# A change to a kernel

A Trainium2 kernel in Tile. Each change is traced through the code before it is run; then its result is given, and at the end why.

## The inputs

From the reference program:

~~~python
D_MODEL = 1024
BATCH = 1
SEQ = 256
DEPTH = 1
CONV_W = D_MODEL
CONV_K = 3
M_HEADS = 8
M_V = D_MODEL
M_DV = M_V // M_HEADS
M_DK = M_DV // 2
M_QK = M_HEADS * M_DK
QK_CONV_K = 4
CHUNK = 64
P_HEADS = 8
N_KEYS = 128
N_EXPERTS = N_KEYS * N_KEYS
P_TOPK = 16
P_DQ = 256
P_DKH = P_DQ // 2
P_BLOCK = 128
EPS = 1e-6
_IN_SIZES = (CONV_W, CONV_W, CONV_W, M_QK, M_QK, M_V, M_V, M_HEADS, M_HEADS, D_MODEL, D_MODEL)
IN_WIDTH = sum(_IN_SIZES)
SPLIT_IDX = tuple(int(s) for s in np.cumsum(_IN_SIZES)[:-1])
HEAD_DIM = 64
N_ATTN_HEADS = 8
ATTN_WIDTH = N_ATTN_HEADS * HEAD_DIM
LRU_WIDTH = D_MODEL - ATTN_WIDTH
N_LRU_BLOCKS = 8
LRU_BLOCK = LRU_WIDTH // N_LRU_BLOCKS
MIX_WIDTH = ATTN_WIDTH + LRU_WIDTH
IN_WIDTH_2 = 3 * ATTN_WIDTH + 2 * LRU_WIDTH
CONV_WIDTH = 4
LRU_C = 8.0
D_FF = 4 * D_MODEL
BLOCK_Q = 128
_drawn_inputs = setup_inputs
def setup_inputs(seed=0):
    out = dict(first_inputs(seed))
    for name, value in second_inputs(seed + 1).items():
        if name != "x":
            out[name + "_2"] = value
    return out
def setup_inputs(seed=0):
    import zlib
    import numpy as np
    out = dict(_drawn_inputs(seed))
    spreads = {}
    factors = {'norm1_pre': 2.814,
     'norm1_post': 3.609,
     'b_igate': 64.0,
     'mh_norm_w': 6.229,
     'norm2_post': 8.0,
     'norm1_g_2': 4.39,
     'conv_b_2': 6.39,
     'b_rg_2': 37.788,
     'b_ig_2': 31.492,
     'q_norm_g_2': 8.0,
     'k_norm_g_2': 8.0,
     'norm2_g_2': 9.342}
    for name, (base, spread) in spreads.items():
        noise = np.random.default_rng([zlib.crc32(name.encode()), seed]).standard_normal(out[name].shape)
        drawn = base * np.exp(spread * noise) if base else spread * noise
        out[name] = __import__('jax').numpy.asarray(drawn.astype(out[name].dtype))
    for name, factor in factors.items():
        out[name] = (out[name] * factor).astype(out[name].dtype)
    return out
~~~

## The kernel

This version passes the check below. Parts that the changes do not touch are left out, as marked.

~~~python
from contextlib import ExitStack
import numpy as np
import concourse.bass as bass
import concourse.tile as tile
from concourse import mybir
from concourse._compat import with_exitstack
F32 = mybir.dt.float32
F32R = mybir.dt.float32r
F16 = mybir.dt.float16
I32 = mybir.dt.int32
U32 = mybir.dt.uint32
AF = mybir.ActivationFunctionType
ALU = mybir.AluOpType
AX = mybir.AxisListType
PSUM = bass.MemoryType.PSUM
D, S, H, NE, TK = 1024, 256, 8, 128, 16
EPS = 1e-6
# ... lines 18 to 26 stand in the diff
F1 = 10
F3 = 2
LB = ('', ())
KO = 3
F2 = 10
KA = 0
KB = 2
NZ, NR, NW, ZR, NX, NY = (7, 1.7, 1.5, 50, 1.05, 1.05)
GROUPS = [(0, 1), (1, 2), (2, 4), (4, 8)]
RUNS = [(a, 16 // (lo + 1)) for lo, hi in GROUPS for a in range(lo, hi)]
NC50 = sum(n for _, n in RUNS) + 8
COLS = {}
_at = 0
for _n, _w in [("n1pre", 8), ("n1post", 8), ("n2pre", 8), ("n2post", 8), ("bada", 48), ("wca", 24), ("wcqk", 32),
               ("mhw", 8), ("n12", 8), ("n22", 8), ("wc2", 16), ("bc2", 4), ("brg", 4), ("big", 4), ("lam", 4),
               ("qg", 1), ("kg", 1), ("bif", 1), ("c", 8)]:
    COLS[_n] = (_at, _w)
    _at += _w
NCOL = _at
CST = {}
NCST = {}
for _t, _l in {"a": [("ident", 128), ("e2", 142), ("sel2", 16)], "b": [("mneg", 128), ("eh", 47), ("dup", 40), ("sel", 8)],
               "c": [("mneg2", 128), ("tri", 128)]}.items():
    _at = 0
    for _n, _w in _l:
        CST[_n] = (_t, _at, _w)
        _at += _w
    NCST[_t] = _at
def constants():
# ... lines 56 to 60 left out
    at("ident")[:] = np.eye(128)
# ... lines 62 to 73 left out
    i16 = np.repeat(np.arange(128), TB)[None, :].repeat(128, 0).astype(np.float16)
    start, size = np.zeros(16), np.zeros(16)
    start[1:8] = np.cumsum([n for _, n in RUNS])[:7]
    start[8:] = sum(n for _, n in RUNS) + np.arange(8)
    size[1:] = np.diff(start)
    pick = np.stack([start, size, np.arange(16)]).repeat(4, 1)[None].repeat(128, 0).astype(np.float16)
    return c, np.ascontiguousarray(i16), pick.reshape(128, 3 * 64)
class Banks:
# ... lines 82 to 84 left out
    def __getitem__(self, at):
        _, j, s = at
        return self.t[j // 2][:, j % 2, s]
@with_exitstack
def body(ctx: ExitStack, tc: tile.TileContext, a: dict):
    nc = tc.nc
    V, A, G, T, SY = nc.vector, nc.scalar, nc.gpsimd, nc.tensor, nc.sync
# ... lines 92 to 103 left out
    col = cp.tile([128, NCOL], F32, name="col")
    epsc = cp.tile([128, 1], F32, name="epsc")
    ones = cp.tile([128, 128], F32, name="ones")
    def C(n, i=None, w=128):
        t, o, ww = CST[n]
        return cst[t][:, o:o + ww] if i is None else cst[t][:, o + i * w:o + i * w + w]
    def K(n, j=0):
        o, _ = COLS[n]
        return col[:, o + j:o + j + 1]
    def KS(n):
        o, w = COLS[n]
        return col[:, o:o + w]
    def load(src):
        raw = sp.tile([128, 2048], F32, tag="raw", name="raw", bufs=3)
        d = SY.dma_start(out=raw, in_=src)
        if len(first) < 3:
            first.append(tc.keep_in_program_order(d))
        return raw
    first = []
    sps = [sp] * 3
    def split(raw, on=V, by=A):
        sps.append(sps.pop(0))
        n = sps.count(sps[0])
        wh = sps[0].tile([128, 1024], F32R, tag="wh", name="wh", bufs=n)
        wl = sps[0].tile([128, 1024], F32R, tag="wl", name="wl", bufs=n)
        by.copy(wh, raw) if by is A else by.tensor_copy(wh, raw)
        last = on.tensor_sub(wl, raw, wh)
        if on is V:
            low_part[:] = [last]
        return wh, wl
    low_part = []
    def chunks(src, blocks, ready=(), late={}, pool_=()):
        at = 0
        for b in blocks:
            raw = ready[b] if b < len(ready) else load(src[b])
            for i in range(2):
                half_ = raw[:, i * 1024:(i + 1) * 1024]
                by, ins = late.get(at, (A, None))
                with tc.issue_after(ins.ins) if ins else ExitStack():
                    made = split(half_, G if at in pool_ else V, by)
                at += 1
                yield made
    def mm3(ps, w, x, start=False, stop=False, skip=False):
        (wh, wl), (xh, xl) = w, x
        n = xl.shape[-1]
        T.matmul(ps, lhsT=wh, rhs=xh, start=start, stop=False, skip_group_check=skip)
        T.matmul(ps[:, :n], lhsT=wh, rhs=xl, start=False, stop=False, skip_group_check=skip)
        return T.matmul(ps, lhsT=wl, rhs=xh, start=False, stop=stop, skip_group_check=skip)
# ... lines 152 to 156 left out
    def wide(ws, out, ps_tile, xh, xl, scale=None):
        ps = [ps_tile() for _ in range(2)]
        for i in range(2):
            wh, wl = next(ws)
# ... lines 161 to 167 left out
        for t in range(2):
            if scale is None:
                o = out(t)
                A.copy(o, ps[t].rearrange("p (a n) -> p a n", n=o.shape[-1]))
            else:
                A.activation(out(t), ps[t], AF.Copy, scale=scale[:, t:t + 1])
    def gemms(pss, ws, xh, xl, n=256, at={}, outer=0):
        for k in range(8):
            for ps, (wh, wl) in zip(pss, ws):
# ... lines 177 to 180 left out
        def low(ps, wl, k):
            return T.matmul(ps, lhsT=wl[:, k * 128:(k + 1) * 128], rhs=xh[:, k, :n], start=False, stop=k == 7)
        for k in range(outer):
# ... lines 184 to 186 left out
            with tc.issue_after(last.ins) if k in at else ExitStack():
                for ps, (_, wl) in zip(pss, ws):
                    last = low(ps, wl, k)
        with tc.issue_after(last.ins):
            for ps, (_, wl) in zip(pss, ws):
                for k in range(outer, 8):
                    last = low(ps, wl, k)
# ... lines 194 to 200 left out
    def acc_tok(acc, *steps, first=False, last=False, then=lambda t, c: None):
        for t in range(2):
            ts_ = slice(t * 128, (t + 1) * 128)
            for c in range(2):
                cs = slice(c * 512, (c + 1) * 512)
                for n, ((wh, wl), (xh, xl)) in enumerate(steps):
                    T.matmul(acc[t][c], lhsT=xh[:, ts_], rhs=wh[:, cs], start=first and n == 0, stop=False)
                    T.matmul(acc[t][c], lhsT=xl[:, ts_], rhs=wh[:, cs], start=False, stop=False)
                    T.matmul(acc[t][c], lhsT=xh[:, ts_], rhs=wl[:, cs], start=False, stop=last and n == len(steps) - 1)
                then(t, c)
    def split_act(hi, lo, src, scale=None):
        if scale is None:
            A.copy(hi, src)
            V.tensor_sub(lo, src, hi)
        else:
            A.activation(hi, src, AF.Copy, scale=scale)
            V.scalar_tensor_tensor(out=lo, in0=src, scalar=scale, in1=hi.bitcast(F32), op0=ALU.mult, op1=ALU.subtract)
    def rsqrt(pool_, ss, scale, eps, n=128):
        s = sp.tile([128, 256], F32, tag="rs", name="rs", bufs=1)
        r = pool_.tile([128, 256], F32, tag="rr", name="rr", bufs=1)
        A.activation(s[:n], ss, AF.Sqrt, bias=eps, scale=scale)
        V.reciprocal(r[:n], s[:n])
        return r
    def table(name):
        tc.keep_in_program_order(A.preload_act_table_set(name))
    def presum(pool_, src, n=8, on=V):
        total = sp.tile([128, 256], F32, tag="rs", name="total", bufs=1)
        A.activation(total, src[:, 0, :], AF.Square)
        for j in range(1, n):
            sq = pool_.tile([128, 256], F32, tag="sq", name="sq", bufs=4)
            A.activation(sq, src[:, j, :], AF.Square)
# ... lines 232 to 234 left out
    def squares(pool_, ps, src, total, n=8):
        T.matmul(ps, lhsT=ones, rhs=total, start=True, stop=n == 8)
        for j in range(n, 8):
            sq = pool_.tile([128, 256], F32, tag="sq", name="sq", bufs=4)
            last = A.activation(sq, src[:, j, :], AF.Square)
            T.matmul(ps, lhsT=ones, rhs=sq, start=False, stop=j == 7)
        return last if n < 8 else None
    def sums(pool_, ps, src, total, n=8):
        last = None
        for j in range(n - 1 if n else 0, 8):
            sq = total
            if j >= n:
                sq = pool_.tile([128, 256], F32, tag="sq", name="sq", bufs=4)
                last = A.activation(sq, src[:, j, :], AF.Square)
            for t in range(2):
                mm = T.matmul(ps[:, 256 + t:257 + t], lhsT=sq[:, t * 128:(t + 1) * 128], rhs=ones[:, 0:1],
                              start=j == max(n - 1, 0) and t == 0, stop=j == 7, skip_group_check=True)
        return last, mm
    def fill(ps, n, after=None):
        with tc.issue_after(after.ins) if after else ExitStack():
            for _ in range(n):
                T.matmul(ps[:, :128], lhsT=ones, rhs=ones, start=True, stop=True)
    def norm(pool_, ps, spare=None, after=None, n=(0, 0)):
        c = pool_.tile([128, 4], F32, tag="rc", name="rc", bufs=1)
        root = A.activation(c[:, 0:2], ps[:, 256:258], AF.Sqrt, bias=epsc, scale=1.0 / D)
# ... lines 260 to 262 left out
        for t in range(2):
            mm = T.matmul(ps[:, t * 128:(t + 1) * 128], lhsT=c[:, 2 + t:3 + t].to_broadcast([128, 128]), rhs=C("ident"),
                          start=t == 0, stop=t == 1, skip_group_check=True)
# ... lines 266 to 268 left out
        return r, mm, root, inv, A.copy(r, ps[:, :256])
    def scaled(src, gain, hh, hl, j):
        A.activation(hh[:, j, :256], src[:, j, :], AF.Copy, scale=gain[:, j:j + 1])
        V.scalar_tensor_tensor(out=hl[:, j, :256], in0=src[:, j, :], scalar=gain[:, j:j + 1],
                               in1=hh[:, j, :256].bitcast(F32), op0=ALU.mult, op1=ALU.subtract)
    def biased(u, bias, hh, hl, j):
        A.activation(hh[:, j, :256], u, AF.Identity, bias=bias[:, j:j + 1])
        return V.scalar_tensor_tensor(out=hl[:, j, :256], in0=u, scalar=bias[:, j:j + 1], in1=hh[:, j, :256].bitcast(F32),
                               op0=ALU.add, op1=ALU.subtract)
    def modulated(pool_, src, r, gain, bias, hh, hl):
        for j in range(8):
            u = pool_.tile([128, 256], F32, tag="u", name="u", bufs=2)
            V.scalar_tensor_tensor(out=u, in0=src[:, j, :], scalar=gain[:, j:j + 1], in1=r, op0=ALU.mult, op1=ALU.mult)
            last = biased(u, bias, hh, hl, j)
        return last
    def norm_tokens(acc, yt, rt):
        def ended(t, c):
# ... lines 286 to 289 left out
            A.activation(rt[:, t, 3:4], rt[:, t, 2:3], AF.Sqrt, bias=epsc, scale=1.0 / D)
            V.reciprocal(rt[:, t, 4:5], rt[:, t, 3:4])
            A.activation(yt[:, t, 0:512], acc[t][0], AF.Copy, scale=rt[:, t, 4:5])
            V.tensor_scalar(out=yt[:, t, 512:1024], in0=acc[t][1], scalar1=rt[:, t, 4:5], scalar2=None, op0=ALU.mult)
        return ended
    def turn_and_add(yt, turned, gain, then, n):
        for t in range(2):
            ts_ = slice(t * 128, (t + 1) * 128)
            for j in range(8):
                T.transpose(turned[t][j // 4][:, j % 4 * 128:j % 4 * 128 + 128], yt[:, t, j * 128:(j + 1) * 128],
                            C("ident"))
            if t == 0:
                fill(mmt(), n)
            for j in range(8):
                V.scalar_tensor_tensor(out=x[:, j, ts_], in0=turned[t][j // 4][:, j % 4 * 128:j % 4 * 128 + 128],
                                       scalar=gain[:, j:j + 1], in1=x[:, j, ts_], op0=ALU.mult, op1=ALU.add)
# ... lines 306 to 308 left out
    def advance(gens, n=1):
        due[0] += n
        for _ in range(int(due[0])):
# ... lines 312 to 336 left out
    ada = cp.tile([128, 48], F32, name="ada")
    prm = cp.tile([128, 32], F32, name="prm")
    lru = cp.tile([128, 17], F32, name="lru")
    def lru_constants(pool_):
        lam = KS("lam")
        sv = pool_.tile([128, 8, 4], F32, name="sv")
        V.scalar_tensor_tensor(out=sv[:, 0, :], in0=lam, scalar=-1.0, in1=lam, op0=ALU.mult, op1=ALU.min)
# ... lines 344 to 355 left out
        V.tensor_scalar(out=sv[:, 7, :], in0=lam, scalar1=-1.0, scalar2=0.0, op0=ALU.mult, op1=ALU.max)
        V.scalar_tensor_tensor(out=sv[:, 7, :], in0=sv[:, 6, :], scalar=2.0, in1=sv[:, 7, :], op0=ALU.mult, op1=ALU.add)
        V.tensor_scalar_mul(lru[:, 0:4], sv[:, 7, :], 2.0)
        V.tensor_scalar_mul(lru[:, 13:17], sv[:, 7, :], -4.0)
        V.tensor_scalar_mul(lru[:, 4:8], KS("brg"), 0.5)
        V.tensor_scalar_mul(lru[:, 8:12], KS("big"), 0.5)
        V.tensor_mul(lru[:, 12:13], K("qg"), K("kg"))
        V.tensor_scalar_mul(lru[:, 12:13], lru[:, 12:13], 0.125)
    with ExitStack() as p1:
        f8 = pool("f8", stack=p1)
        m1 = pool("m1", stack=p1)
        sps.append(pool("sp1", stack=p1))
        crow = m1.tile([128, 1024], F32, name="crow")
        cc = m1.tile([128, 8], F32, name="ccol")
        tc.keep_in_program_order(SY.dma_start(out=cc, in_=a["c"]))
        A.dma_start(out=col, in_=a["cols"])
        A.dma_start(out=cst["a"], in_=a["ca"])
        def slot_of(name, slot, dt=F32):
            return f8.tile([128, 2080], dt, tag=f"s{slot}", name=name)
        def big(name, slot, dt=F32):
            return slot_of(name, slot, dt)[:, :2048].rearrange("p (j n) -> p j n", j=8)
        def product(raw, j):
            scr = m1.tile([128, 1024], F32, tag="adas", name="scr", bufs=1)
            return V.scalar_tensor_tensor(out=scr, in0=raw, scalar=0.5, in1=crow, op0=ALU.mult, op1=ALU.mult,
                                          accum_out=ada[:, j:j + 1])
        def adapt():
            for b in range(16):
                raw = m1.tile([128, 2048], F32, tag="araw", name="araw", bufs=2)
                SY.dma_start(out=raw, in_=a["wada"][8 + b])
                for i in range(2):
                    tc.keep_in_program_order(product(raw[:, i * 1024:(i + 1) * 1024], 16 + 2 * b + i))
                    yield
        bo, _ = COLS["bada"]
        def gains(at, w, out, one):
            V.tensor_add(out, ada[:, at:at + 8], col[:, bo + at:bo + at + 8])
            return V.scalar_tensor_tensor(out=out, in0=out, scalar=one, in1=w, op0=ALU.add, op1=ALU.mult)
        hh, hl = halves()
        pm = ExitStack()
        psl = pool("psl", PSUM, pm)
        def bank(tag, n=512):
            return psl.tile([128, 512], F32, tag=tag, name=tag, bufs=1)[:, :n]
# ... lines 397 to 405 stand in the diff
        A1, B1, one, half, cs, ct = (m1.tile([128, 8], F32, name=n) for n in ("A1", "B1", "one", "half", "cs", "ct"))
        rc = m1.tile([128, 4], F32, tag="rc", name="rc", bufs=1)
# ... lines 408 to 426 stand in the diff
        def load_c(e, _):
            A.activation(ct, cc, AF.Tanh, scale=0.5)
            V.scalar_tensor_tensor(out=cs, in0=ct, scalar=1.0, in1=cc, op0=ALU.add, op1=ALU.mult)
            V.tensor_scalar_add(one, col[:, bo + 8:bo + 16], 1.0)
            V.tensor_mul(one, one, KS("n1pre"))
# ... lines 432 to 451 stand in the diff
                A.activation(sq, x[:, j, :], AF.Square)
                plan(e + 1, sums_of, sq, j)
        def sums_of(sq, j):
            for t in range(2):
                T.matmul(aux[:, 256 + t:257 + t], lhsT=sq[:, t * 128:(t + 1) * 128], rhs=ones[:, 0:1],
                         start=j == 0 and t == 0, stop=j == 7, skip_group_check=True)
        def norm_of():
            A.activation(rc[:, 0:2], aux[:, 256:258], AF.Sqrt, bias=epsc, scale=1.0 / D)
            V.reciprocal(rc[:, 2:4], rc[:, 0:2])
            for t in range(2):
                T.matmul(aux[:, t * 128:(t + 1) * 128], lhsT=rc[:, 2 + t:3 + t].to_broadcast([128, 128]), rhs=C("ident"),
                         start=False, stop=t == 1, skip_group_check=True)
            A.copy(r1, aux[:, :256])
        def load_w(e, n):
            if n == 6:
                raws[3] = sp.tile([128, 2048], F32, tag="raw", name="raw", bufs=3)
            p = halfload(raws[n // 2], a["wqk"][n // 2], n % 2)
            if n < 4:
                sps.append(sps.pop(0))
                nb = sps.count(sps[0])
                wh, wl = (sps[0].tile([128, 1024], F32R, tag=t, name=t, bufs=nb) for t in ("wh", "wl"))
            else:
                t = f8.tile([128, 2080], F32R, tag=f"s{n - 2 if n < 7 else 9}", name="w4")
                wh, wl = t[:, :1024], t[:, 1024:2048]
            A.copy(wh, p)
            ws.append((wh, wl))
            plan(e + 1, lambda: V.tensor_sub(wl, p, wh.bitcast(F32)))
            if n < 7:
# ... lines 480 to 501 stand in the diff
        def normed_of(k):
# ... lines 503 to 513 stand in the diff
            A.activation(hh[:, k, :256], u[:, k, :], AF.Identity, bias=B1[:, k:k + 1])
            plan(len(ORD.split()) + 2, low_of, k)
        def low_of(k):
            V.scalar_tensor_tensor(out=hl[:, k, :256], in0=u[:, k, :], scalar=B1[:, k:k + 1],
                                   in1=hh[:, k, :256].bitcast(F32), op0=ALU.add, op1=ALU.subtract)
        ready_w, ready_s, ready_b = [], [], []
        def first_products(n, k):
            if n is None:
                ready_s.append(k)
                pairs = [(i, k) for i in ready_w]
            else:
                ready_w.append(n)
                pairs = [(n, i) for i in ready_s]
            for n, k in pairs:
                T.matmul(pss[n][:, :256], lhsT=ws[n][0][:, k * 128:(k + 1) * 128], rhs=xh[:, k, :256], start=k == 0,
                         stop=False, skip_group_check=True)
        def last_products(n, k):
            if n is None:
                ready_b.append(k)
                pairs = [(i, k) for i in low]
            else:
                low.append(n)
                pairs = [(n, i) for i in ready_b]
            for n, k in pairs:
                for w_, x_ in ((0, xl), (1, xh)):
# ... lines 539 to 545 stand in the diff
            for f, args in agenda[e]:
                f(*args)
        qz = big("qz", 2)
        G.memset(qz, 0.0)
        bg = []
        bg_ada = [adapt()]
        def later_gains():
            gains(16, KS("n1post"), prm[:, 0:8], 0.0)
            gains(32, KS("n2pre"), prm[:, 8:16], 1.0)
            V.tensor_add(prm[:, 16:24], ada[:, 24:32], col[:, bo + 24:bo + 32])
            return gains(40, KS("n2post"), prm[:, 24:32], 0.0)
        kk = big("kk", 3)
        def conv(src, taps, w, out, j):
            A.activation(out, src[:, 0:256], AF.Copy, scale=w(0, j))
            for i in range(1, taps):
                V.scalar_tensor_tensor(out=out, in0=src[:, i:i + 256], scalar=w(i, j), in1=out, op0=ALU.mult,
                                       op1=ALU.add)
        def unit_qk(ps, j):
            pad = m1.tile([128, 259], F32, tag="pad", name="pad", bufs=2)
            V.memset(pad[:, 0:3], 0.0)
            if j < 7:
                V.tensor_reduce(out=B1[:, j:j + 1], in_=ps[:, 256:258], axis=AX.X, op=ALU.add)
                V.tensor_mul(pad[:, 3:259], ps[:, :256], r1)
                A.activation(pad[:, 3:259], pad[:, 3:259], AF.Identity, bias=B1[:, j:j + 1])
            else:
                A.copy(pad[:, 3:259], ps)
            y = m1.tile([128, 256], F32, tag="cv", name="cv", bufs=2)
            conv(pad, 4, lambda i, j: K("wcqk", 8 * i + j), y, j)
            t = m1.tile([128, 256], F32, tag="cvt", name="cvt", bufs=2)
            A.activation(t, y, AF.Tanh, scale=0.5)
            if j < 4:
                for i in range(2):
                    s_ = slice(64 * i, 64 * i + 64)
                    V.scalar_tensor_tensor(out=qz[s_, 2 * j + i, :], in0=t[s_], scalar=1.0, in1=y[s_], op0=ALU.add,
                                           op1=ALU.mult)
            else:
                V.scalar_tensor_tensor(out=kk[:, j - 4, :], in0=t, scalar=1.0, in1=y, op0=ALU.add, op1=ALU.mult)
        floor = m1.tile([40, 256], F32, name="floor")
        negm = m1.tile([40, 256], F32R, name="negm")
        selr = m1.tile([40, 8], F32R, name="selr")
        def spread_row(row, h):
            ps = bct()
            T.matmul(ps, lhsT=selr[:, h:h + 1].to_broadcast([40, 128]), rhs=row, start=True, stop=True)
            return ps
        def parts(out, src, at):
            n = out.shape[0]
            A.copy(out, src)
            V.tensor_sub(out[at:], src[at:n], out[at:].bitcast(F32))
        acol = m1.tile([128, 2, 2, 8], F32, name="acol")
        rw = m1.tile([128, 5, 256], F32, name="rw")
        def gates(wif):
            wifh, wifl = (m1.tile([128, 8, 72], F32R, name=n) for n in ("wifh", "wifl"))
            A.copy(selr, C("sel")[:40])
            split_act(wifh, wifl, wif)
            pif = bank("num", 256)
            for k in range(8):
                mm3(pif[:72], (wifh[:, k, :], wifl[:, k, :]), (hh[:, k, :256], hl[:, k, :256]), start=k == 0, stop=k == 7)
            V.tensor_scalar(out=rw[:72, 0, :], in0=pif[:72], scalar1=K("bif")[:72], scalar2=None, op0=ALU.add)
            f = rw[64:72]
            V.scalar_tensor_tensor(out=f[:, 1, :], in0=f[:, 0, :], scalar=-1.0, in1=f[:, 0, :], op0=ALU.mult, op1=ALU.min)
            A.activation(f[:, 2, :], f[:, 1, :], AF.Exp)
            A.activation(f[:, 3, :], f[:, 2, :], AF.Ln, bias=1.0)
# ... lines 608 to 610 left out
            T.matmul(pf[:40], lhsT=C("dup")[64:72], rhs=f[:, 4, :], start=True, stop=True)
            g = rw[:40]
            V.tensor_copy(g[:, 1, :], pf[:40])
            onesr = ones[:40, 0:1].to_broadcast([40, 256])
            V.tensor_tensor_scan(out=g[:, 2, :], data0=onesr, data1=g[:, 1, :], initial=0.0, op0=ALU.mult, op1=ALU.add)
            V.tensor_sub(g[:, 3, :], g[:, 0, :], g[:, 2, :])
            V.tensor_tensor_scan(out=g[:, 4, :], data0=onesr, data1=g[:, 3, :], initial=0.0, op0=ALU.mult, op1=ALU.max)
            V.tensor_add(g[:, 1, :], g[:, 2, :], g[:, 4, :])
            A.activation(floor, g[:, 1, :], AF.Exp, scale=-1.0)
# ... lines 620 to 622 left out
            for t in range(2):
                T.transpose(pt[:, 8 * t:8 * t + 8], g[:8, 3, t * 128:(t + 1) * 128], C("ident")[:8, :8])
                T.transpose(pt[:, 16 + 8 * t:24 + 8 * t], floor[:8, t * 128:(t + 1) * 128], C("ident")[:8, :8])
            V.tensor_copy(acol, pt[:, :32].rearrange("p (i t h) -> p i t h", i=2, t=2))
        v = slot_of("v", 4).rearrange("p (t h n) -> p t h n", t=2, h=8)
        V.memset(v[:, :, :, 128:130], 1.0)
        cv = chunks(a["wv"], range(4), pool_=PV)
        cst["b"] = m1.tile([128, NCST["b"]], F32, name="cb")
        for t in ORD2.split():
            n = int(t[1])
            if t[0] == "l":
                wif = m1.tile([128, 8, 72], F32, name="wif")
                tc.keep_in_program_order(SY.dma_start(out=wif, in_=a["wif"].rearrange("p (k n) -> p k n", k=8)))
                SY.dma_start(out=cst["b"], in_=a["cb"])
            elif t[0] == "q":
                pss.append(mmt())
                gemm(pss[-1], ws[7], hh, hl)
            elif t[0] == "u":
                unit_qk(pss[n], n)
# ... lines 642 to 645 left out
        num_, sto = big("num", 5).rearrange("p (t j) n -> p t (j n)", t=2), big("sto", 9)
        dv = m1.tile([128, 4, 8, 2], F32, name="dv")
        def head(h):
            sc = bank("sc", 384)
            kj = kk[:, h // 2, :]
            T.matmul(sc[:, 0:256], lhsT=kj[:, 0:128], rhs=qz[:, h, :], start=True, stop=True)
            T.matmul(sc[:, 256:384], lhsT=kj[:, 128:256], rhs=qz[:, h, 128:256], start=True, stop=True)
            nb = spread_row(negm, h)
            yield
            w = m1.tile([128, 384], F32, tag="mw", name="mw", bufs=2)
            V.scalar_tensor_tensor(out=w[:, 0:128], in0=nb[:, 0:128], scalar=acol[:, 0, 0, h:h + 1], in1=C("mneg"),
                                   op0=ALU.add, op1=ALU.add)
            V.scalar_tensor_tensor(out=w[:, 256:384], in0=nb[:, 128:256], scalar=acol[:, 0, 1, h:h + 1], in1=C("mneg"),
                                   op0=ALU.add, op1=ALU.add)
            V.tensor_scalar(out=w[:, 128:256], in0=nb[:, 128:256], scalar1=acol[:, 0, 0, h:h + 1], scalar2=None,
                            op0=ALU.add)
            A.activation(w, w, AF.Exp)
            yield
            V.scalar_tensor_tensor(out=w, in0=sc, scalar=0.03125, in1=w, op0=ALU.mult, op1=ALU.mult)
            yield
            num = bank("num").rearrange("p (t n) -> p t n", t=2)
            for t, i in ((0, 0), (1, 0), (1, 1)):
                T.matmul(num[:, t, :130], lhsT=w[:, (t + i) * 128:(t + i + 1) * 128], rhs=v[:, i, h, :],
                         start=t == 0, stop=(t, i) != (1, 0), skip_group_check=True)
            yield
            d = dv[:, :, h, :]
            A.activation(d[:, 0, :], num[:, :, 128], AF.Abs)
            V.tensor_max(d[:, 0, :], d[:, 0, :], acol[:, 1, :, h])
            V.scalar_tensor_tensor(out=d[:, 0, :], in0=d[:, 0, :], scalar=EPS * 128.0, in1=d[:, 0, :], op0=ALU.mult,
                                   op1=ALU.mult)
            sq = m1.tile([128, 256], F32, tag="sq", name="sq", bufs=4)
            for t in range(2):
                A.activation(sq[:, :128], num[:, t, :128], AF.Square, accum_out=d[:, 1, t:t + 1])
            A.copy(num_[:, :, h * 128:(h + 1) * 128], num[:, :, :128])
# ... lines 680 to 686 left out
        for j in range(8):
            pc = mmt()
            gemm(pc, next(cw), hh, hl)
            cc = m1.tile([128, 256], F32, tag="cc", name="cc", bufs=2)
            A.copy(cc, pc)
# ... lines 692 to 694 left out
            pad = m1.tile([128, 259], F32, tag="pad", name="pad", bufs=2)
            V.memset(pad[:, 0:2], 0.0)
            V.tensor_mul(pad[:, 2:258], px, cc)
            y = m1.tile([128, 256], F32, tag="cv", name="cv", bufs=2)
# ... lines 699 to 704 left out
            if j in ORD3:
                unit_qk(pss[ORD3[j]], ORD3[j])
            advance(bg, 2)
            advance(bg_ada, 2)
        for j, w in enumerate(chunks(a["wo"], range(4))):
            ps = mmt()
            gemm(ps, w, hh, hl)
            A.activation(sto[:, j, :], ps, AF.Tanh, scale=0.5)
# ... lines 713 to 717 left out
        A.activation(dv[:, 2], dv[:, 2], AF.Sqrt, scale=4.0 / 128.0)
        V.reciprocal(dv[:, 3], dv[:, 2])
        tga, tgm = big("tga", 2), big("tgm", 3)
        for j, w in enumerate(chunks(a["wga"], range(4))):
            ps = mmt()
            gemm(ps, w, hh, hl)
            A.activation(tga[:, j, :], ps, AF.Tanh, scale=0.5)
            advance(bg_ada)
        ymh, yml = big("ymh", 4, F32R), big("yml", 8, F32R)
        def normed():
            for h in range(8):
                ps = bct()
                for t in range(2):
                    n = num_[:, t, h * 128:(h + 1) * 128]
                    A.activation(n, n, AF.Copy, scale=dv[:, 3, h, t:t + 1])
                    T.transpose(ps[:, t * 128:(t + 1) * 128], n, C("ident"))
                u = m1.tile([128, 256], F32, tag="u", name="u", bufs=2)
                V.scalar_tensor_tensor(out=u, in0=sto[:, h, :], scalar=1.0, in1=ps, op0=ALU.add, op1=ALU.mult)
# ... lines 736 to 738 left out
        for j, w in enumerate(chunks(a["wgm"], range(4))):
            ps = mmt()
            gemm(ps, w, hh, hl)
            last = A.activation(tgm[:, j, :], ps, AF.Tanh, scale=0.5)
# ... lines 743 to 784 left out
    with ExitStack() as p2:
# ... lines 786 to 793 left out
        pss = [mmt(258), gt()[:, :258], gt()[:, :258], mmt(258)]
        ss2 = pacc.tile([128, 512], F32, tag="acc0", name="ss2")[:, :258]
        r2 = []
        gemms(pss, wq, hh, hl, 258, at={KA: lambda: sums(m2, ss2, x, total2, 6)[1],
                                              KB: lambda: (r2.append(norm(m2, ss2)), r2[0][1])[1]}, outer=KO)
        r2 = r2[0][0]
        made = modulated(m2, x, r2, prm[:, 8:16], prm[:, 16:24], hh, hl)
        h2h, h2l = hh, hl
        io16 = m2.tile([128, 128, TB], F16, name="io16")
        A.dma_start(out=io16, in_=a["io16"].rearrange("p (i t) -> p i t", t=TB))
# ... lines 804 to 810 left out
        def z_chunk(i, w, ps=None):
            s_ = i // 32
            if s_ not in zt:
                zt[s_] = zq[s_ % 3].tile([128, 32, 256], F32, tag=f"z{s_ % 3}", name="z")
# ... lines 815 to 821 left out
        def route(t, hq, st):
            sc = st
# ... lines 824 to 899 left out
        A.dma_start(out=pick, in_=a["pick"].rearrange("p (c a h) -> p c a h", c=3, a=16))
# ... lines 901 to 905 left out
        A.dma_start(out=sk, in_=a["sk"].rearrange("p (h n) -> p h n", h=16))
# ... lines 907 to 1057 left out
    with ExitStack() as p3:
# ... lines 1059 to 1069 left out
        A.dma_start(out=cst["c"], in_=a["cc"])
        selr = m3.tile([104, 16, 64], F32R, name="selr")
        wg = m3.tile([128, 2, 4, 128], F32, name="wg")
        A.dma_start(out=wg, in_=a["wg"].rearrange("p (g j n) -> p g j n", g=2, j=4))
# ... lines 1074 to 1083 left out
        pss, ws = [mmt(), mmt(), pz.tile([128, 512], F32, tag="o", name="mm3", bufs=1)[:, :256],
# ... lines 1085 to 1091 left out
        V.tensor_scalar(out=e2, in0=ssx[:104], scalar1=EPS / D, scalar2=EPS * EPS, op0=ALU.mult, op1=ALU.add)
# ... lines 1093 to 1114 left out
        def row_norms():
            for j in range(8):
                row_sums(j)
            V.scalar_tensor_tensor(out=rr, in0=rows, scalar=1.0 / 64, in1=e2, op0=ALU.mult, op1=ALU.add)
            A.activation(rr, rr, AF.Sqrt)
            V.reciprocal(rr, rr)
            A.copy(selr, C("sel2")[:104, :, None].to_broadcast([104, 16, 64]))
            A.copy(rp_, rr)
# ... lines 1123 to 1129 left out
        def gates_of(*js):
# ... lines 1131 to 1136 left out
            for pg, j in zip(pgs, js):
                for g_, dst in ((0, tr), (1, ti_)):
                    A.activation(dst[:, j, :], pg[:, g_, :], AF.Tanh, scale=0.5,
                                 bias=lru[:, 4 + 4 * g_ + j:5 + 4 * g_ + j])
                A.activation(av[:, j, :], tr[:, j, :], AF.Exp, scale=lru[:, 13 + j:14 + j], bias=lru[:, 13 + j:14 + j])
                last = A.activation(tr[:, j, :], tr[:, j, :], AF.Tanh, scale=lru[:, j:j + 1], bias=lru[:, j:j + 1])
                V.scalar_tensor_tensor(out=u2[:, j, :], in0=ti_[:, j, :], scalar=1.0, in1=u2[:, j, :], op0=ALU.add,
                                       op1=ALU.mult)
                V.scalar_tensor_tensor(out=u2[:, j, :], in0=av[:, j, :], scalar=1.0, in1=u2[:, j, :], op0=ALU.add,
                                       op1=ALU.mult)
# ... lines 1147 to 1149 left out
        for j in range(4):
# ... lines 1151 to 1158 left out
            A.activation(u2[:, j, :], pad[:, 0:256], AF.Identity, scale=K("wc2", j), bias=K("bc2", j))
            for i in range(1, 4):
                V.scalar_tensor_tensor(out=u2[:, j, :], in0=pad[:, i:i + 256], scalar=K("wc2", 4 * i + j),
                                       in1=u2[:, j, :], op0=ALU.mult, op1=ALU.add)
        gl = big("gl", F32, 4)
        for j in range(4):
            ps = mmt()
            gemm(ps, next(cx), hh, hl)
            if j == 1:
                last = gates_of(2, 3)
                with tc.issue_after(last.ins):
                    last = A.activation(tr, tr, AF.Sqrt, scale=0.25)
            V.tensor_mul(gl[:, j, :], ps, r3)
            rb = spread_head(j)
            for i in range(2):
                s_ = slice(64 * i, 64 * i + 64)
                V.scalar_tensor_tensor(out=q2[s_, 2 * j + i, :], in0=qk[s_, j, :], scalar=lru[s_, 12:13],
                                       in1=rb[s_], op0=ALU.mult, op1=ALU.mult)
# ... lines 1177 to 1185 left out
        def recurrence():
            for j in range(4):
                V.tensor_mul(u2[:, j, :], u2[:, j, :], tr[:, j, :])
                V.tensor_tensor_scan(out=u2[:, j, :], data0=av[:, j, :], data1=u2[:, j, :], initial=0.0, op0=ALU.mult,
                                     op1=ALU.add)
# ... lines 1191 to 1193 left out
        def scores():
            for h in range(8):
# ... lines 1196 to 1201 left out
                V.tensor_tensor(out=zs[:, 0:3:2, :], in0=zc3[:, 0:3:2, :],
                                in1=C("mneg2")[:, None, :].to_broadcast([128, 2, 128]), op=ALU.add)
                A.copy(zs[:, 1, :], zc3[:, 1, :])
                A.activation(e, zs, AF.Abs)
                with tc.issue_after(last.ins):
                    A.activation(e, e, AF.Exp, scale=-1.0)
                    A.activation(e, e, AF.Ln, bias=1.0)
                V.scalar_tensor_tensor(out=e, in0=zs, scalar=0.0, in1=e, op0=ALU.max, op1=ALU.add)
                yield
        def attention():
            for h0 in range(0, 8, 2):
                Rs = [mmt(384).rearrange("p (c t) -> p c t", c=3) for _ in range(2)]
                for h, R in zip((h0, h0 + 1), Rs):
                    e = e8[:, h]
                    T.matmul(R[:, 0:2, :], lhsT=C("tri"), rhs=e[:, 0:2, :], start=True, stop=False)
                    T.matmul(R[:, 1, :], lhsT=ones, rhs=e[:, 2, :], start=False, stop=True)
                    T.matmul(R[:, 2, :], lhsT=C("tri"), rhs=e[:, 2, :], start=True, stop=True)
                for h, R in zip((h0, h0 + 1), Rs):
                    V.tensor_sub(zs8[:, h], zs8[:, h], R)
# ... lines 1221 to 1250 left out
        for j in range(8):
            V.tensor_add(x[:, j, :], x[:, j, :], acc[:, j, :])
            scaled(x, KS("n22"), hh, hl, j)
        acc = [[pacc.tile([128, 512], F32, tag=f"acc{2 * t + c}", name="acc") for c in range(2)] for t in range(2)]
        xt = zs8.rearrange("p h c t -> p (h c t)")[:, :2048].rearrange("p (t n) -> p t n", t=2)
        def turn(i):
            t, q = divmod(i, 4)
            pt = pz.tile([128, 512], F32, tag=("o", "zr")[i % 2], name="pt", bufs=1)
            for k in range(2):
                T.transpose(pt[:, k * 128:(k + 1) * 128], x[:, 2 * q + k, t * 128:(t + 1) * 128], C("ident"))
            A.copy(xt[:, t, q * 256:(q + 1) * 256], pt[:, :256])
        cu, cd = chunks(a["wup"], range(16)), chunks(a["wdn"], range(16))
        pss, ws = [mmt(), mmt(), pz.tile([128, 512], F32, tag="o", name="mm3", bufs=1)[:, :256],
                   pz.tile([128, 512], F32, tag="zr", name="mm4", bufs=1)[:, :256]], [next(cu) for _ in range(4)]
        fill(pss[3], F3)
        gemms(pss, ws, hh, hl)
        mid = []
        for n in range(32):
            if n < 4:
                ps = pss[n]
# ... lines 1271 to 1276 left out
            mid.append((m3.tile([128, 256], F32R, tag="mh", name="mh", bufs=3),
# ... lines 1278 to 1284 left out
            if n == 8:
# ... lines 1286 to 1288 left out
                V.tensor_scalar(out=r4, in0=ssx[:, 256:258], scalar1=1.0 / D, scalar2=EPS, op0=ALU.mult, op1=ALU.add)
# ... lines 1290 to 1292 left out
        def finish(t, c):
            for h in range(2):
                at = slice(c * 512 + h * 256, c * 512 + h * 256 + 256)
                V.scalar_tensor_tensor(out=xt[:, t, at], in0=acc[t][c][:, h * 256:h * 256 + 256], scalar=r4[:, t:t + 1],
                                       in1=xt[:, t, at], op0=ALU.mult, op1=ALU.add)
                if h or (t, c) == (1, 1):
                    at = slice(at.start if (t, c) == (1, 1) else c * 512, at.stop)
                    SY.dma_start(out=a["out"].rearrange("p (t n) -> p t n", t=2)[:, t, at], in_=xt[:, t, at])
        acc_tok(acc, *[(next(cd), mid[k]) for k in (30, 31)], last=True, then=finish)
def layout(x, c, w_ada, b_ada, norm1_pre, norm1_post, w_in, conv_a_w, conv_qk_w, b_igate, b_fgate, mh_norm_w,
           w_branch_a, w_branch_m, w_out, norm2_pre, norm2_post, peer_wq, peer_subkeys, peer_u, peer_v, norm1_g_2,
           w_in_2, conv_w_2, conv_b_2, w_rg_2, b_rg_2, w_ig_2, b_ig_2, lru_lambda_2, q_norm_g_2, k_norm_g_2, w_out_2,
           norm2_g_2, w_up_2, w_down_2):
    n = lambda v: np.asarray(v)
    ca = np.ascontiguousarray
    def feat(v):
        v = n(v).reshape(-1, 128)
        return v.T
    def colchunks(w, starts):
        w3 = w.reshape(8, 128, -1)
        blk = [np.stack([w3[:, :, s:s + 128] for s in starts[i:i + 2]], 0) for i in range(0, len(starts), 2)]
        return ca(np.stack(blk, 0).transpose(0, 3, 1, 2, 4)).reshape(len(blk), 128, 2048)
    def wide(w, c0, nb):
        w3 = w.reshape(8, 128, -1)[:, :, c0:c0 + 256 * nb].reshape(8, 128, nb, 256)
        return ca(w3.transpose(2, 1, 0, 3)).reshape(nb, 128, 2048)
    def rows(w):
        nb = w.shape[0] // 256
        return ca(w.reshape(nb, 2, 128, 1024).transpose(0, 2, 1, 3)).reshape(nb, 128, 2048)
    r = {}
# ... lines 1322 to 1329 stand in the diff
        cols[:, o:o + w] = v
    put("c", feat(c))
    put("n1pre", feat(norm1_pre)), put("n1post", feat(norm1_post))
    put("n2pre", feat(norm2_pre)), put("n2post", feat(norm2_post))
    put("bada", feat(b_ada)), put("wca", feat(conv_a_w)), put("wcqk", feat(conv_qk_w)), put("mhw", feat(mh_norm_w))
    put("n12", feat(norm1_g_2)), put("n22", feat(norm2_g_2)), put("wc2", feat(conv_w_2)), put("bc2", feat(conv_b_2))
    put("brg", feat(b_rg_2)), put("big", feat(b_ig_2)), put("lam", feat(lru_lambda_2))
    put("qg", np.concatenate([n(q_norm_g_2)[0]] * 2)[:, None]), put("kg", np.concatenate([n(k_norm_g_2)[0]] * 2)[:, None])
    o = COLS["bif"][0]
    cols[0:8, o], cols[32:40, o], cols[64:72, o] = n(b_igate)[0], n(b_igate)[0], n(b_fgate)[0]
    r["cols"] = cols
    w = n(w_in)[0]
    c128 = lambda s, k: [s + 128 * i for i in range(k)]
    r["wqk"] = colchunks(w, c128(3072, 8))
    r["wv"] = wide(w, 4096, 4)
    r["wcxb"] = colchunks(w, [s + 128 * j for j in range(8) for s in (0, 2048, 1024)])
    r["wo"] = colchunks(w, c128(5120, 8))
    wif = np.zeros((128, 8, 72), np.float32)
    w3 = w.reshape(8, 128, -1).transpose(1, 0, 2)
    wif[:, :, 0:8] = wif[:, :, 32:40] = w3[:, :, 6144:6152]
    wif[:, :, 64:72] = w3[:, :, 6152:6160]
    r["wif"] = wif.reshape(128, 576)
    r["wga"] = colchunks(w, c128(6160, 8))
    r["wgm"] = colchunks(w, c128(7184, 8))
    r["wba"] = colchunks(n(w_branch_a)[0], c128(0, 8))
    r["wbm"] = colchunks(n(w_branch_m)[0], c128(0, 8))
    r["wout"] = rows(n(w_out)[0])
    r["wq"] = colchunks(n(peer_wq)[0], c128(0, 16))
    r["sk"] = ca(n(peer_subkeys)[0].reshape(16, 128, 128).transpose(2, 0, 1)).reshape(128, 2048)
    u = n(peer_u)[0].reshape(128, 64, 2, 8, 128)
    r["uT"] = ca(u.transpose(1, 4, 2, 3, 0)).reshape(64, 128, 2048)
    r["ev"] = ca(n(peer_v)[0].reshape(128, 64, 2048).transpose(1, 0, 2))
    w = n(w_in_2)[0]
    r["wqk2"] = colchunks(w, c128(0, 8))
    r["wv2"] = wide(w, 1024, 2)
    r["wxg"] = colchunks(w, c128(1536, 8))
# ... lines 1366 to 1371 left out
    r["wg"] = wg.reshape(128, 1024)
    order = [4, 5, 6, 7, 0, 1, 2, 3]
    r["wout2"] = rows(n(w_out_2)[0].reshape(8, 128, 1024)[order].reshape(1024, 1024))
    r["wup"] = colchunks(n(w_up_2)[0], c128(0, 32))
# ... lines 1376 to 1379 left out
def kernel(**inputs):
# ... lines 1381 to 1394 left out
    o = r.results[0]["out_0_dram"].reshape(128, 2, 1024)
    return np.ascontiguousarray(o.transpose(1, 0, 2)).reshape(1, 256, 1024)
~~~

## The check

Each version is built for the chip and then run in the instruction-level simulator with its race detector on. The run must end, and the outputs must be finite and agree with the reference within bounds. A version can fail by a data race, a semaphore race, a deadlock, NaN or inf, wrong values, a read of memory that it has not written, or a refusal by the build. The simulator fills memory that was never written with NaN and refuses most reads of bytes that still belong to an earlier tile. Tile gives a tile its slot at its first write; tiles of one tag take their slots in the order in which the code first writes them, while other ready work may be reordered; a deadlock over slots is found when the kernel is built.

## Change 1, to the kernel above

~~~diff
--- before.py
+++ after.py
@@ -18,9 +18,9 @@
 NEG = -1e30
 GS = 2.0 ** 14
 TB = 8
-ORD = "C S0 X0 S1 X1 W0 S2 S3 W1 S4 W2 S5 W3 S6 S7 B0 W4 B1 W5 B2 W6 B3 B4 B5 B6 B7 W7"
+ORD = "C S0 R X0 S1 X1 S2 W0 S3 S4 W1 S5 S6 W2 S7 W3 B0 B1 W4 B2 W5 B3 W6 B4 B5 B6 B7 W7"
 ORD2 = "u0 u1 q7 v0 u4 v1 l0 u7 u2 v2 g0 v3"
-NS = 5
+BY_PE = "S0 S2 S4 S6 B0 B1".split()
 ORD3 = {0: 5, 2: 6, 4: 3}
 F0 = 6
 PV = ()
@@ -397,9 +397,8 @@
         def bct():
             return bank("bc", 256)
         pss = [pmm.tile([128, 512], F32, tag="mm", name="mm", bufs=2)[:, :258] for _ in range(2)]
-        rows2 = [bank(t) for t in ("den", "ssq")]
         scl = bank("psb")
-        pss += [bank("sc", 258), rows2[0][:, :258], bank("num", 258), rows2[1][:, :258], scl[:, :258]]
+        pss += [bank(t, 258) for t in ("sc", "den", "num", "ssq")] + [scl[:, :258]]
         aux = bank("bc")
         xh, xl = (slot_of(n, i, F32R)[:, :2064].rearrange("p (j n) -> p j n", j=8) for n, i in (("xh", 6), ("xl", 7)))
         u = big("u", 5)
@@ -408,19 +407,37 @@
         r1 = m1.tile([128, 256], F32, name="r1")
         raws = [sp.tile([128, 2048], F32, tag="raw", name="raw", bufs=3) for _ in range(3)]
         raws.append(None)
-        stage, ws, done, low = {}, [], [], []
+        stage, ws, low = [], [], []
         def halfload(raw, src, i):
             h_ = slice(i * 1024, (i + 1) * 1024)
             tc.keep_in_program_order(SY.dma_start(out=raw[:, h_], in_=src[:, h_]))
             return raw[:, h_]
-        def adaload(src, t, n):
-            b = (t, n // 2)
-            if n % 2 == 0:
-                if b in (("S", 0), ("S", 3), ("B", 2)):
-                    stage[b] = slot_of("araw", 8)[:, :2048]
-                else:
-                    stage[b] = m1.tile([128, 2048], F32, tag="araw", name="araw", bufs=2)
-            return halfload(stage[b], src[n // 2], n % 2)
+        def adaload(t, n):
+            if len(stage) % 2 == 0:
+                made = slot_of("araw", 8)[:, :2048] if len(stage) in (0, 6, 12) else \
+                    m1.tile([128, 2048], F32, tag="araw", name="araw", bufs=2)
+            else:
+                made = stage[-1]
+            stage.append(made)
+            if f"{t}{n}" in BY_PE:
+                i, src = BY_PE.index(f"{t}{n}"), a["wsc"]
+            else:
+                i, src = n, a["wada"][4:] if t == "S" else a["wada"]
+            raw = made[:, len(stage) % 2 * 1024:len(stage) % 2 * 1024 + 1024]
+            tc.keep_in_program_order(SY.dma_start(out=raw, in_=src[i // 2, :, i % 2 * 1024:i % 2 * 1024 + 1024]))
+            return raw
+        def ada_block(t, k):
+            raw = adaload(t, k)
+            if f"{t}{k}" not in BY_PE:
+                j = k + (8 if t == "S" else 0)
+                tc.keep_in_program_order(product(raw, j))
+                return ada[:, j:j + 1], 1.0
+            i = BY_PE.index(f"{t}{k}")
+            ps = scl[:, 128 * (i % 4):128 * (i % 4) + 128]
+            for i in range(8):
+                T.matmul(ps, lhsT=raw[:, i * 128:(i + 1) * 128], rhs=cs[:, i:i + 1].to_broadcast([128, 128]),
+                         start=i == 0, stop=i == 7, skip_group_check=True)
+            return ps[:, 0:1], 0.5
         agenda = {}
         def plan(at, f, *args):
             agenda.setdefault(at, []).append((f, args))
@@ -432,20 +449,18 @@
             V.tensor_scalar_mul(half, KS("n1pre"), 0.5)
             for n in range(F0):
                 T.matmul(scl[:, :128], lhsT=ones, rhs=ones, start=True, stop=True)
-            plan(6, row_of_c)
-        def row_of_c():
-            for i in range(2):
-                for k in range(4):
-                    T.matmul(rows2[i][:, k * 128:(k + 1) * 128], lhsT=cs[:, 4 * i + k:4 * i + k + 1].to_broadcast([128, 128]),
-                             rhs=C("ident"), start=k == 0, stop=k == 3, skip_group_check=True)
-                A.copy(crow[:, i * 512:(i + 1) * 512], rows2[i])
+        def load_row(e, _):
+            tc.keep_in_program_order(SY.dma_start(out=crow, in_=a["crow"]))
+            scr = m1.tile([128, 1024], F32, tag="adas", name="tc", bufs=1)
+            A.activation(scr, crow, AF.Tanh, scale=0.5)
+            V.scalar_tensor_tensor(out=crow, in0=scr, scalar=1.0, in1=crow, op0=ALU.add, op1=ALU.mult)
         def load_x(e, n):
             js = slice(4 * n, 4 * n + 4)
             tc.keep_in_program_order(SY.dma_start(out=x[:, js, :], in_=a["xT"].rearrange("p (j t) -> p j t", j=8)[:, js, :]))
             for i in range(2):
-                plan(e + 3 + i, squares_of, e + 3 + i, 4 * n + 2 * i)
+                plan(9 + 4 * n + 2 * i, squares_of, 9 + 4 * n + 2 * i, 4 * n + 2 * i)
             if n:
-                plan(e + 7, norm_of)
+                plan(17, norm_of)
         def squares_of(e, j0):
             for j in range(j0, j0 + 2):
                 sq = m1.tile([128, 256], F32, tag="sq", name="sq", bufs=4)
@@ -480,22 +495,11 @@
                 plan(e + 1, first_products, n, None)
                 plan(e + 2, last_products, n, None)
         def load_scale(e, k):
-            if k >= NS:
-                tc.keep_in_program_order(product(adaload(a["wada"][4:], "S", k), 8 + k))
-                plan(e + 1, gain_of, k)
-                plan(e + 2, first_products, None, k)
-                plan(max(e + 3, 13), normed_of, k)
-                return
-            raw = adaload(a["wsc"], "S", k)
-            for i in range(8):
-                T.matmul(scl[:, 128 * (k % 4):128 * (k % 4) + 128], lhsT=raw[:, i * 128:(i + 1) * 128],
-                         rhs=cs[:, i:i + 1].to_broadcast([128, 128]), start=i == 0, stop=i == 7, skip_group_check=True)
-            plan(e + 1, gain_of, k)
-            plan(max(e + 3, 13), normed_of, k)
+            plan(e + 1, gain_of, k, *ada_block("S", k))
+            plan(max(e + 3, 18), normed_of, k)
             plan(e + 2, first_products, None, k)
-        def gain_of(k):
-            by_pe = scl[:, 128 * (k % 4):128 * (k % 4) + 1], half
-            s_, w_ = by_pe if k < NS else (ada[:, 8 + k:9 + k], KS("n1pre"))
+        def gain_of(k, s_, factor):
+            w_ = half if factor == 0.5 else KS("n1pre")
             V.scalar_tensor_tensor(out=A1[:, k:k + 1], in0=s_, scalar=w_[:, k:k + 1], in1=one[:, k:k + 1], op0=ALU.mult,
                                    op1=ALU.add)
             scaled(x, A1, xh, xl, k)
@@ -503,11 +507,10 @@
             V.scalar_tensor_tensor(out=u[:, k, :], in0=x[:, k, :], scalar=A1[:, k:k + 1], in1=r1, op0=ALU.mult,
                                    op1=ALU.mult)
         def load_shift(e, k):
-            product(adaload(a["wada"], "B", k), k)
-            plan(e + 1, shift_of, k)
+            plan(e + 1, shift_of, k, *ada_block("B", k))
             plan(e + 2, last_products, None, k)
-        def shift_of(k):
-            V.tensor_add(B1[:, k:k + 1], ada[:, k:k + 1], col[:, bo + k:bo + k + 1])
+        def shift_of(k, s_, factor):
+            A.activation(B1[:, k:k + 1], s_, AF.Identity, scale=factor, bias=col[:, bo + k:bo + k + 1])
             A.copy(xh[:, k, 256:257], B1[:, k:k + 1])
             V.tensor_sub(xh[:, k, 257:258], B1[:, k:k + 1], xh[:, k, 256:257].bitcast(F32))
             A.copy(xl[:, k, 256:258], xh[:, k, 256:258])
@@ -539,7 +542,7 @@
                     T.matmul(pss[n], lhsT=ws[n][w_][:, k * 128:(k + 1) * 128], rhs=x_[:, k, :], start=False,
                              stop=k == 7 and w_ == 1, skip_group_check=True)
         for e, t in enumerate(ORD.split()):
-            {"X": load_x, "C": load_c, "W": load_w, "S": load_scale, "B": load_shift}[t[0]](e, int(t[1:] or 0))
+            {"X": load_x, "C": load_c, "R": load_row, "W": load_w, "S": load_scale, "B": load_shift}[t[0]](e, int(t[1:] or 0))
             for f, args in agenda.pop(e, ()):
                 f(*args)
         for e in sorted(agenda):
@@ -1322,8 +1325,8 @@
     r["xT"] = ca(n(x)[0].reshape(256, 8, 128).transpose(2, 1, 0)).reshape(128, 2048)
     w = n(w_ada)[0]
     r["wada"] = ca(w.reshape(1024, 24, 2, 128).transpose(1, 3, 2, 0)).reshape(24, 128, 2048)
-    r["c"] = feat(c)
-    r["wsc"] = colchunks(w, [1024 + 128 * i for i in range(6)])
+    r["c"], r["crow"] = feat(c), n(c).reshape(1, 1024).repeat(128, 0)
+    r["wsc"] = colchunks(w, [1024 * (t[0] == "S") + 128 * int(t[1:]) for t in BY_PE])
     cols = np.zeros((128, NCOL), np.float32)
     def put(name, v):
         o, w = COLS[name]
~~~

### Trace

1. Hunks in order.
   - ORD gains a token R between S0 and X0 and is otherwise reordered. NS goes and BY_PE (six names) comes.
   - `rows2` is gone. Tags sc, den, num and ssq are taken by `bank(t, 258)`, with psb as `scl`.
   - `stage` becomes a list. `adaload` picks the buffer (slot 8 or tag araw), the half and the source, and the new `ada_block` computes by PE into `scl` or by `product` into `ada`.
   - `row_of_c` gives way to `load_row`, which uses `crow`, tag adas and a new DRAM input.
   - `load_x` plans squares and norm at fixed events 9 to 17.
   - `load_scale`, `gain_of`, `load_shift` and `shift_of` take the operand and a factor. `normed_of` moves to at least 18.
   - The dispatch table gains R. The layout adds `crow` and rebuilds `wsc`.

2. Event numbers from the new ORD: C 0, S0 1, R 2, X0 3, S1 4, X1 5, S2 6, W0 7, S3 8, S4 9, W1 10, S5 11, S6 12, W2 13, S7 14, W3 15, B0 16, B1 17, W4 18, B2 19, W5 20, B3 21, W6 22, B4 23, B5 24, B6 25, B7 26, W7 27. Each event first calls its loader, then runs `agenda.pop(e, ())`.

3. Bank names: `pss` is mm, mm, sc, den, num, ssq, psb, the same seven banks in the same order as before. The removed `rows2` matmuls and copies were the only printed users of the full-width den and ssq tiles. This closes.

4. Does `adaload` overwrite half a buffer? Call 0: len 0, new slot 8 tile, len becomes 1, half 1024:2048. Call 1: `stage[-1]`, len becomes 2, half 0:1024. New tiles come at len 0, 2, ..., 14, with slot 8 at 0, 6 and 12 (pairs S0/S1, S6/S7, B4/B5). These are the pairs of the old code. Two halves per tile, each written once and read by its own block. This closes.

5. Do the sources match? BY_PE index 0..5 is S0, S2, S4, S6, B0, B1. `wsc` has six starts 1024, 1280, 1536, 1792, 0, 128, hence three blocks of two, and `src[i // 2]` with half `i % 2` hits each one. For S1, `wada[4:]` block 0 half 1 is feature block 9, which goes to `ada` column 9. For B2, `wada` block 1 half 0 goes to column 2. These are correct.

6. Does the inner `for i in range(8)` spoil `ps`? `ps` is sliced before the loop rebinds `i`, so it does not. Columns of `scl`: S0 0, S2 128, S4 256, S6 384, B0 0, B1 128. S0 is consumed at event 2 and B0 written at 16. S2 is consumed at 7 and B1 written at 17. `first_products` for n=6 enters the bank at event 23, after B1's read at 18. A later start=True clears bits and leaves data, as the Trainium skill states in "PSUM — Partial Sum Buffer", and each earlier group is already complete. This closes.

7. Factors: cs = (tanh(c/2)+1)c is twice silu. The PE path of scale uses `half`, and that of shift uses scale=0.5 with a per-partition bias. The product path has 0.5 inside and factor 1.0. An ACTIVATE reading a [128,1] PSUM or SBUF column is legal. The values agree.

8. `crow`: the DMA of [128,1024] is at event 2, tanh goes to the adas scratch, then the product in place with identical access patterns. The first reader is S1 at event 4. S0 goes by PE and needs only `cs` from event 0. The layout repeats c in natural feature order, which matches the last axis of `wada`. This closes.

9. Squares: X0 plans 9 (j 0,1) and 11 (2,3), X1 plans 13 and 15, sums come at 10, 12, 14 and 16, and norm at 17. `normed_of` is earliest at 18, so `r1` is written first. `aux` gets start at j=0, t=0 and stop at j=7. This closes.

10. Does every `gain_of` find x? `gain_of(k)` calls `scaled(x, A1, xh, xl, k)`, which reads `src[:, j, :]` in `A.activation` and again in `V.scalar_tensor_tensor`. S7: load at 14, gain at 15, X1 at 5, fine. S4: load at 9, gain at 10, fine. S1: load at 4, gain at 5, reading `x[:, 1, :]` from X0 at 3, fine. S0: load at 1, so `plan(e + 1, gain_of, 0, ...)` files it at 2.

11. Event 2 is now R. The loop calls `load_row`, then pops agenda 2 and runs `gain_of(0)`. `A1[:, 0:1]` is ready from `scl` and `one`. But `x[:, 0, :]` is written by `load_x(3, 0)`, whose `SY.dma_start(out=x[:, js, :], ...)` is traced only at event 3. Under the old ORD "C S0 X0", event 2 was X0 itself, and its DMA preceded the popped `gain_of(0)`. R pushed X0 behind it.

12. Can the scheduler mend that order? Dependencies are taken from the order of the code, so the later DMA becomes a write that must follow the read, not its producer. The printed lines hold no earlier writer of x. The tile's creation is in left-out lines, and the version before the change relied on `load_x` for its contents. Hence the read of `x[:, 0, :]` meets bytes without a writer, and its result would enter `xh[:, 0]` and `xl[:, 0]`, which feed every q/k product.

13. Remaining: `first_products` starts at event 8 with W0, where `ready_s` begins with 0, so start falls on k=0. `last_products` for B0 runs at 18, after `shift_of(0)` at 17. No fault in either.

14. Weighing: the rest of the change is consistent. The read of x by `gain_of(0)` one event before its load is fixed by the code order and met on every schedule, at the very start of the kernel. The forecast is a read of memory never written. A NaN further on would be its consequence.

Verdict before the run: it reads memory that it has not written, or goes out of bounds (chance of passing: 4 in 100).

### Result

The version read memory that it had not written, or went out of bounds.

~~~text
RuntimeError: Attempt to read data for sbuf tensor x_71 (id: 10) accessed memory that's uninitialized
~~~

## Trying a fix

Step 11 found it: x_71 in the message is x, and `gain_of(0)` at event 2 reads it before X0 at 3. The same slip recurs with `u`: `shift_of(0)` runs at 17 and reads `u[:, 0, :]`, which `normed_of(0)` writes at 18. Both orders need mending.

~~~diff
--- before.py
+++ after.py
@@ -19,5 +19,5 @@
 GS = 2.0 ** 14
 TB = 8
-ORD = "C S0 R X0 S1 X1 S2 W0 S3 S4 W1 S5 S6 W2 S7 W3 B0 B1 W4 B2 W5 B3 W6 B4 B5 B6 B7 W7"
+ORD = "C S0 X0 R S1 X1 S2 W0 S3 S4 W1 S5 S6 W2 S7 W3 B0 B1 W4 B2 W5 B3 W6 B4 B5 B6 B7 W7"
 ORD2 = "u0 u1 q7 v0 u4 v1 l0 u7 u2 v2 g0 v3"
 BY_PE = "S0 S2 S4 S6 B0 B1".split()
@@ -508,5 +508,5 @@
                                    op1=ALU.mult)
         def load_shift(e, k):
-            plan(e + 1, shift_of, k, *ada_block("B", k))
+            plan(max(e + 1, 18), shift_of, k, *ada_block("B", k))
             plan(e + 2, last_products, None, k)
         def shift_of(k, s_, factor):
~~~

X0 at event 2 loads x before `gain_of(0)`; R at 3 still precedes S1 at 4. At 18 every `normed_of` was filed by event 14, so it runs before `shift_of(0)`, and `last_products` for B0 follows. B0's column 0 of `scl` survives B1's matmuls, which use columns 128 to 255. The left-out host lines that pass `crow` remain a small risk; a pass is likely. Chance of passing: 88 in 100.

The patched version passed the check.

The pass confirms both orders together; neither hunk was run alone, and the patched version was not run on a chip. The patch cures the fault. It gives up R's place before X0, so the request for `crow` follows that for the first half of x, and B0's shift joins B1's at event 18. Moving only the `hh` activation out of `shift_of` to a later event would keep B0's copies into `xh` and `xl` at 17.

## Why change 1 failed

Tile orders a read only after writes that stand earlier in the code, and here the code order is the agenda's: an event's loader first, then `agenda.pop(e, ())` in the order of filing. Before the change X0 was event 2, so its loader ran before the popped `gain_of(0)`.

The second read follows the same rule. The old floor of 13 for `normed_of` lay below the first `shift_of`, at 16 with B0 at 15; the new floor of 18 lies above it. The failing run stopped before it could show this. With both actions in one event the filing order decides: S0 files `normed_of(0)` at event 1 and B0 files `shift_of(0)` at 16, so the producer comes first.

A chip would be harmed too (not run): nothing makes the first read wait for the load, so the first feature block of `xh` and `xl` could be built from stale bytes. The early read of `u` would likewise put stale bytes into `hh`.

The trace in hindsight. The forecast was right, and by the true cause: steps 10 and 11 decided it. Two statements are false. Step 12: `xh[:, 0]` and `xl[:, 0]` "feed every q/k product". `load_w` files `first_products` and `last_products` only for `n < 7`, and the product of W7 is `gemm(pss[-1], ws[7], hh, hl)`, which does not read them. Step 14: "the rest of the change is consistent". `shift_of(0)` at 17 reads `u[:, 0, :]`, first written by `normed_of(0)` at 18. Step 9 had the 18 and step 13 the 17, but neither set them side by side. The patched version does not have this second fault. Step 12 leaned on left-out lines for the absence of an earlier writer of x, and the message settles that doubt.

To carry over. When a change reorders an agenda of events or moves a fixed event number, recompute for each planned reader the event of its producer, for every buffer it reads. Remember that a loader runs before the actions popped at its event, and that actions of one event run in the order in which they were filed.
